# A change to a kernel

A Trainium2 kernel in Tile. Each change is traced through the code before it is run; then its result is given, and at the end why.

## The inputs

From the reference program:

~~~python
D_MODEL = 2048
BATCH = 1
SEQ = 256
DEPTH = 1
D_SSM = 1024
SSM_GROUP = 16
N_SSM_GROUPS = D_SSM // SSM_GROUP
SSM_STATE = 64
DT_MIN = 1e-3
DT_MAX = 1e-1
N_HEADS = 8
HEAD_DIM = 128
D_ATT = N_HEADS * HEAD_DIM
Q_BLOCK = 128
N_BRANCHES = 2
D_IN_PROJ = D_SSM + 3 * D_ATT + N_BRANCHES * D_MODEL
N_EXPERT_GROUPS = 4
EXPERTS_PER_GROUP = 8
N_EXPERTS = N_EXPERT_GROUPS * EXPERTS_PER_GROUP
TOP_K_IN_GROUP = 2
D_FF_EXPERT = 512
EPS = 1e-6
kernel_name = "hybrid_s5_stickbreaking_hmoe_block"
~~~

The reference program's inputs, by name, type and shape:

~~~text
x: float32 [1, 256, 2048]
attn_norm_g: float32 [1, 2048]
w_in: float32 [1, 2048, 8192]
lambda_re: float32 [1, 64, 64]
lambda_im: float32 [1, 64, 64]
log_dt: float32 [1, 64]
ssm_b_re: float32 [1, 64, 64, 16]
ssm_b_im: float32 [1, 64, 64, 16]
ssm_c_re: float32 [1, 64, 16, 64]
ssm_c_im: float32 [1, 64, 16, 64]
ssm_d: float32 [1, 1024]
w_glu: float32 [1, 1024, 1024]
q_norm_g: float32 [1, 128]
k_norm_g: float32 [1, 128]
w_branch_ssm: float32 [1, 1024, 2048]
w_branch_att: float32 [1, 1024, 2048]
w_out: float32 [1, 2048, 2048]
ffn_norm_g: float32 [1, 2048]
router_group_w: float32 [1, 2048, 4]
router_group_b: float32 [1, 4]
router_expert_w: float32 [1, 2048, 32]
router_expert_b: float32 [1, 32]
expert_w_gate: float32 [1, 32, 2048, 512]
expert_w_up: float32 [1, 32, 2048, 512]
expert_w_down: float32 [1, 32, 512, 2048]
~~~

## The kernel

This version passes the check below. Parts that the changes do not touch are left out, as marked.

~~~python
import math
from contextlib import ExitStack
import concourse.bass as bass
import concourse.tile as tile
from concourse import mybir
from concourse._compat import with_exitstack
from concourse.masks import make_identity
F32 = mybir.dt.float32
F32R = mybir.dt.float32r
I32 = mybir.dt.int32
AF = mybir.ActivationFunctionType
OP = mybir.AluOpType
AX = mybir.AxisListType
PSUM = bass.MemoryType.PSUM
P = 128
T = 256
D = 2048
EPS = 1e-6
NE = 32
CAP = 32
BIG = 1.0e4
U_LATE = (2, 1)
SHORT = 0.1
D_MERGE = 1
D_X2 = 2
D_ROUTE = 3
# ... lines 27 to 29 left out
U_TR = 3
W0 = 22
SIN_AT = 13
HOLD = 8
X2_AT = 24
TAILB = (24, 24, 0, 0)
LSPLIT = 512
NEG = -1.0e30
MAGIC = 12582912.0
WARM = (36, 8)
class Meter:
    def __init__(self, eng, load, key):
        self.eng, self.load, self.key = eng, load, key
    def __getattr__(self, name):
        f = getattr(self.eng, name)
        def call(out, *args, **kw):
# ... lines 46 to 48 left out
            if self.key == "vec":
                fast = name in ("tensor_scalar", "tensor_copy")
                size = n
                if name == "tensor_reduce":
                    size = 1
                    for d in args[0].shape[1:]:
                        size *= d
                t = 0.065 + size * (0.00055 if fast else 0.00105) + (SHORT if n <= 40 else 0.0)
            elif self.key == "act":
                t = 0.1 + n * 0.00085
            elif name == "transpose":
                t = 0.11
            elif args[1].dtype == F32R:
                t = max(n, 256) / 2400.0
            else:
                t = 4 * n / 2400.0 * (out.shape[0] / 128.0)
                if out.shape[0] == P and n <= 256:
                    t += 0.107
            self.load[self.key] += t
# ... lines 68 to 70 left out
def hybrid_block(ctx, tc, A, out):
    nc = tc.nc
    load = {"vec": 0.0, "act": 0.0, "pe": 0.0}
    vec = Meter(nc.vector, load, "vec")
    act = Meter(nc.scalar, load, "act")
    pe = Meter(nc.tensor, load, "pe")
    sp, pool = nc.sync, nc.gpsimd
    U = {i: ctx.enter_context(tc.tile_pool(name=f"u{i}", bufs=1)) for i in range(11) if i != 6}
    def unit(i, shape, dt, name):
        return U[i].tile(shape, dt, name=name, tag="u")
    def slot(h, shape, dt, name):
        return hp.tile(shape, dt, name=name, tag=f"h{h}")
    cp = ctx.enter_context(tc.tile_pool(name="cp", bufs=1))
    wctx = ExitStack()
    cq = wctx.enter_context(tc.tile_pool(name="cq", bufs=1))
    wp = wctx.enter_context(tc.tile_pool(name="wp", bufs=3))
    hp = wctx.enter_context(tc.tile_pool(name="hp", bufs=1))
    pacc = ctx.enter_context(tc.tile_pool(name="pacc", bufs=4, space=PSUM))
    pbg = ctx.enter_context(tc.tile_pool(name="pbg", bufs=2, space=PSUM))
    ctx.enter_context(tc.manual_schedule())
    def acc_tile(name="acc"):
        return pacc.tile([P, 512], F32, name=name, tag="acc")
    def bg_tile(k):
        return pbg.tile([P, 512], F32, name="bg" + "ab"[k], tag="bg" + "ab"[k])
    blocks = []
    def add_block(src, nk, begin, mm, fin):
        blocks.append((src, nk, begin, mm, fin))
    subs = []
    raw_t, hl_t = {}, {}
    def dma(i):
        if i >= len(subs):
            return
        src, s = subs[i][:2]
        raw_t[i] = wp.tile([P, 2, 512], F32, name="raw", tag="raw")
        sp.dma_start(raw_t[i], src[:, 2 * s:2 * s + 2, :])
    def split(i):
        if i >= len(subs):
            return
        raw = raw_t.pop(i)
        h = wp.tile([P, 2, 512], F32R, name="wh", tag="wh")
        l = wp.tile([P, 2, 512], F32R, name="wl", tag="wl")
        act.copy(h, raw)
        vec.tensor_tensor(l, raw, h, op=OP.subtract)
        hl_t[i] = (h, l)
# ... lines 115 to 117 left out
    g1 = cq.tile([P, 16], F32, name="g1")
    small = cq.tile([P, 3, 32], F32, name="lamdt")
    cq.tile([P, 88], F32, name="level")
    dsk = cq.tile([P, 16], F32, name="dsk")
    qkg = cq.tile([P, 2], F32, name="qkg")
    g2 = cp.tile([P, 16], F32, name="g2")
    wrg = cq.tile([P, 16, 36], F32, name="wrg")
    rbias = cp.tile([P, 36], F32, name="rbias")
    ones = cp.tile([P, P], F32, name="ones")
    vec.memset(ones, 1.0)
    tiny = cq.tile([P, 1], F32, name="tiny")
    act.activation(tiny, ones[:, 0:1], AF.Copy)
    ident = cp.tile([P, P], F32, name="ident")
    make_identity(nc, ident)
    uge = cq.tile([P, P], F32, name="uge")
    pool.affine_select(out=uge, in_=ones, pattern=[[-1, P]], compare_op=OP.is_ge, fill=0.0,
                       base=0, channel_multiplier=1)
    ult = cp.tile([P, P], F32, name="ult")
    pool.affine_select(out=ult, in_=ones, pattern=[[1, P]], compare_op=OP.is_gt, fill=0.0,
                       base=0, channel_multiplier=-1)
    nmask = cq.tile([P, P], F32, name="nmask")
    pool.memset(nmask, 0.0)
    pool.affine_select(out=nmask, in_=nmask, pattern=[[1, P]], compare_op=OP.is_gt, fill=NEG,
                       base=0, channel_multiplier=-1)
    dmask = cq.tile([P, 32], F32, name="dmask")
    pool.memset(dmask, 0.0)
    for i in range(4):
        pool.affine_select(out=dmask, in_=dmask, pattern=[[-1, 32]], compare_op=OP.not_equal, fill=1.0,
                           base=-32 * i, channel_multiplier=1)
    iota = cp.tile([P, 32], F32, name="iota")
    pool.iota(iota, pattern=[[1, 32]], base=0, channel_multiplier=0, allow_small_or_imprecise_dtypes=True)
    eidx = cp.tile([P, 1], F32, name="eidx")
    pool.iota(eidx, pattern=[[1, 1]], base=0, channel_multiplier=1, allow_small_or_imprecise_dtypes=True)
    iotan = cp.tile([P, 32], F32, name="iotan")
    vec.tensor_scalar(iotan, iota, -BIG, None, op0=OP.add)
    desc = cp.tile([P, 8], F32, name="desc")
    vec.tensor_scalar(desc, iota[:, 0:8], -1.0, 8.0, op0=OP.mult, op1=OP.add)
    def rsqrt(y, v, t):
        act.activation(t, v, AF.Sqrt)
        vec.reciprocal(y, t)
        vec.tensor_tensor(t, y, y, op=OP.mult)
        vec.tensor_tensor(t, t, v, op=OP.mult)
        vec.tensor_scalar(t, t, -0.5, 1.5, op0=OP.mult, op1=OP.add)
        vec.tensor_tensor(y, y, t, op=OP.mult)
    rstd = cq.tile([P, 2], F32, name="rstd")
    rstdp = cq.tile([P, 2], F32, name="rstdp")
# ... lines 164 to 167 left out
    prog = {"step": 0}
    def b_orient(src, nk, lh, ll, fin, flag=None, par=False):
        st = {}
        def begin():
            if flag:
                need(flag)
            st["a"] = [acc_tile() for _ in range(2)]
        def mm(s, h, l):
            last = s == nk // 2 - 1
            for t01 in ((0,), (1,)) if last else ((0, 1),):
                for x, w in ((lh, h), (ll, h), (lh, l)):
                    for kk in range(2):
                        k = 2 * s + kk
                        for t in t01:
                            tt = slice(t, T, 2) if par else slice(t * P, t * P + P)
                            pe.matmul(st["a"][t], x(k)[:, tt], w[:, kk], start=(k == 0 and w is h and x is lh),
                                      stop=(k == nk - 1 and w is l))
        add_block(src, nk, begin, mm, lambda: fin(st["a"]))
    def a_orient(src, nk, rh, rl, fin, banks, flag=None):
        st = {}
        def begin():
            if flag:
                need(flag)
            st["a"] = banks()
        def mm(s, h, l):
            for x, w in ((rh, h), (rl, h), (rh, l)):
                for kk in range(2):
                    k = 2 * s + kk
                    for m in range(4):
                        pe.matmul(st["a"][m][:, 0:T], w[:, kk, m * P:m * P + P], x(k),
                                  start=(k == 0 and w is h and x is rh), stop=(k == nk - 1 and w is l))
        add_block(src, nk, begin, mm, lambda: fin(st["a"]))
    acc4 = lambda: [acc_tile() for _ in range(4)]
    def u_fin(n):
        return lambda a: later(U_LATE[n], lambda: u_out(n)(a))
    def u_out(n):
        def f(a):
            need("rstd")
            for t in range(2):
                act.activation(uP[:, 16 * n:16 * n + 16, t], a[t].rearrange("p (g h) -> p g h", h=32), AF.Copy,
                               scale=rstdp[:, t:t + 1])
            for c in range(2):
                later(U_TR + c, lambda c=c: u_tr(2 * n + c))
        return f
    def u_tr(c):
        ps = bg_tile(c % 2)
        for i in range(4):
            b = 4 * c + i
            pe.transpose(ps[:, P * i:P * i + P], uP[:, 2 * b:2 * b + 2].rearrange("p g t h -> p (g t h)"), ident)
        act.copy(uS[:, 4 * c:4 * c + 4], ps.rearrange("p (i c) -> p i c", i=4))
        if c == 3:
            prog["u"] = True
    for n in range(2):
        b_orient(A["win"][n], 16, lambda k: xh[:, k], lambda k: xl[:, k], u_fin(n), par=True)
    nu = len(blocks)
    S = {}
    def qkv_fin(which, half):
        def f(a):
            if which == 0 and half == 0:
                S["vq"] = unit(9, [P, 4, 1024], F32, "vq")
                S["qk"] = unit(3, [P, 2, 2, 1024], F32, "qk")
            if which == 2 and half == 0:
                S["v"] = S["vq"][:, 0:2]
            for t in range(2):
                dst = (S["v"][:, t] if which == 2 else S["qk"][:, which, t])[:, 512 * half:512 * half + 512]
                act.activation(dst, a[t], AF.Copy, scale=rstd[:, t:t + 1])
            prog[("qkv", which, half)] = True
        return f
    for which in range(3):
        for half in range(2):
            b_orient(A["win"][2 + 2 * which + half], 16, lambda k: xh[:, k], lambda k: xl[:, k], qkv_fin(which, half))
    def gate_fin(which, n):
        def f(a):
            if n == 0:
                need("qkT" if which == 1 else "att")
                S["gate", which] = unit(3 if which == 1 else 4, [P, 2, D], F32, f"gate{which}")
            for t in range(2):
                act.activation(S["gate", which][:, t, 512 * n:512 * n + 512], a[t], AF.Sigmoid,
                               scale=rstd[:, t:t + 1])
        return f
    for n in range(4):
        b_orient(A["win"][12 + n], 16, lambda k: xh[:, k], lambda k: xl[:, k], gate_fin(1, n))
    YA = {}
    def att_fin(n):
        def f(a):
            c = slice(512 * n, 512 * n + 512)
            for t in range(2):
                g = S["gate", 1][:, t, c]
                vec.tensor_tensor(g, a[t], g, op=OP.mult)
        return f
# ... lines 258 to 261 left out
    def glu_fin(n):
        def f(a):
            if n == 0:
                ys = unit(7, [P, 2, 8, T], F32R, "ys")
                S["ys"] = (ys[:, 0], ys[:, 1])
            for m in range(4):
                b = 4 * n + m
                act.activation(uT[:, b], a[m][:, 0:T], AF.Sigmoid)
                vec.tensor_tensor(uT[:, b], uT[:, b], yT[:, b], op=OP.mult)
            for m in range(0, 4, 2):
                b = slice(4 * n + m, 4 * n + m + 2)
                act.copy(S["ys"][0][:, b], uT[:, b])
                vec.tensor_tensor(S["ys"][1][:, b], uT[:, b], S["ys"][0][:, b], op=OP.subtract)
        return f
    for n in range(2):
        a_orient(A["wglu"][n], 8, lambda k: S["z"][0][:, k], lambda k: S["z"][1][:, k], glu_fin(n), acc4, "z")
    def ssm_fin(n):
        def f(a):
            c = slice(512 * n, 512 * n + 512)
            if n == 0:
                S["m"] = [unit(j, [P, 2, 8, T], F32R, f"m{j}") for j in (1, 0)]
            for t in range(2):
                g = S["gate", 0][:, t, c]
                m = S["gate", 1][:, t, c]
                vec.tensor_tensor(g, a[t], g, op=OP.mult)
                vec.tensor_tensor(m, m, g, op=OP.add)
            for t in range(2):
                later(D_MERGE, lambda t=t: merge_tr(n, t))
        return f
    def merge_tr(n, t):
        ps = bg_tile(t)
        for i in range(4):
            k = 4 * n + i
            pe.transpose(ps[:, P * i:P * i + P], S["gate", 1][:, t, P * k:P * k + P], ident)
        tt = slice(P * t, P * t + P)
        pv = ps.rearrange("p (i c) -> p i c", i=4)
        ks = slice(4 * (n % 2), 4 * (n % 2) + 4)
        m = S["m"][n // 2]
        act.copy(m[:, 0, ks, tt], pv)
        vec.tensor_tensor(m[:, 1, ks, tt], pv, m[:, 0, ks, tt], op=OP.subtract)
    for n in range(4):
        b_orient(A["wbs"][n], 8, lambda k: S["ys"][0][:, k], lambda k: S["ys"][1][:, k], ssm_fin(n))
    ssq = cp.tile([P, 2, 4], F32, name="ssq")
    def out_fin(n):
        def f(a):
            c = slice(512 * n, 512 * n + 512)
            x2 = S["x2"]
            if n == 0:
                S["xt2"] = {}
                S["lg"] = [bg_tile(1), bg_tile(1)]
            for t in range(2):
                vec.tensor_tensor(x2[:, t, c], x2[:, t, c], a[t], op=OP.add)
            for t in range(2):
                later(D_X2 if n < 3 else 1, lambda t=t: x2_tr(n, t))
            for t in range(2):
                later(D_ROUTE if n < 3 else 2, lambda t=t: route_mm(n, t))
        return f
    def x2_tr(n, t):
        ps = bg_tile(0)
        for i in range(4):
            k = 4 * n + i
            pe.transpose(ps[:, P * i:P * i + P], S["x2"][:, t, P * k:P * k + P], ident)
        xt = S["xt2"][n, t] = slot((2 * n + t) % 4, [P, 4, P], F32, "xt2")
        act.copy(xt, ps.rearrange("p (i c) -> p i c", i=4))
        junk = slot(4 + (2 * n + t) % 4, [P, 512], F32, "junk")
        xs = S["x2"][:, t, 512 * n:512 * n + 512]
        if n < 3:
            act.activation(junk, xs, AF.Square, accum_out=ssq[:, t, n:n + 1])
            if n == 2 and t == 1:
                act.activation(tiny, ones[:, 0:1], AF.Sqrt)
        else:
            vec.scalar_tensor_tensor(junk, xs, 1.0, xs, op0=OP.mult, op1=OP.mult, accum_out=ssq[:, t, n:n + 1])
    def route_mm(n, t):
        for i in range(4):
            k = 4 * n + i
            pe.matmul(S["lg"][t][:, 0:36], S["xt2"][n, t][:, i], wrg[:, k], start=(k == 0), stop=(k == 15))
# ... lines 338 to 344 left out
    def x_one(k):
        act.activation(xh[:, k], xT[:, k], AF.Copy, scale=g1[:, k:k + 1])
        vec.scalar_tensor_tensor(xl[:, k], xT[:, k], g1[:, k:k + 1], xh[:, k], op0=OP.mult, op1=OP.subtract)
    def x_prep(k0):
        for k in range(k0, k0 + 2):
            x_one(k)
    def x_load(k0, k1):
        sp.dma_start(xT[:, k0:k1], A["xT"][:, k0:k1])
    raw0 = wp.tile([P, 2, 512], F32, name="raw", tag="raw")
    src0 = subs[0][0]
    nc.scalar.dma_start(g1, A["g1"])
    for k in range(2):
        x_load(k, k + 1)
        sp.dma_start(raw0[:, k], src0[:, k])
    dma(1)
    x_load(2, 4)
    dma(2)
    x_load(4, 8)
    wps = acc_tile()
    for _ in range(W0):
        pe.transpose(wps[:, 0:P], ident, ident)
    hl_t[0] = tuple(wp.tile([P, 2, 512], F32R, name=n, tag=n) for n in ("wh", "wl"))
    for k in range(2):
# ... lines 368 to 375 left out
    BC = unit(8, [P, 8, 32, 16], F32, "BC")
    def side_load(k):
        if k == 0:
            sp.dma_start(dsk, A["ssm_d"])
            sp.dma_start(qkg, A["qkg"])
            sp.dma_start(g2, A["g2"])
            sp.dma_start(rbias, A["rb"])
        elif k < 5:
            sp.dma_start(BC[:, k - 1], A["bc"][:, k - 1])
        else:
            sp.dma_start(wrg, A["wr"])
            prog["side"] = True
    rtmp = cq.tile([P, 3, 2, 2], F32, name="rtmp")
    xsq01 = slot(0, [P, 2, T], F32, "xsq01")
    xsq = [xsq01[:, 0], xsq01[:, 1], slot(1, [P, T], F32, "xsq2")]
    def init_stats():
        yield 0
        for at, j, red in ((4, 0, None), (6, 1, (0, 0, 8)), (9, 2, (1, 8, 12)), (12, 3, (2, 12, 16))):
            while prog["step"] < at:
                if prog["step"] == 2 and "sl" not in prog:
                    prog["sl"] = True
                    side_load(0)
                yield 0
# ... lines 399 to 405 left out
        side_load(5)
        ps = bg_tile(0)
        for o in range(2):
            for t in range(2):
                tt = slice(t, T, 2) if o else slice(P * t, P * t + P)
                for j in range(3):
                    pe.matmul(ps[:, 2 * o + t:2 * o + t + 1], xsq[j][:, tt], ones[:, 0:1], start=(j == 0), stop=(j == 2))
# ... lines 413 to 415 left out
        vec.tensor_copy(rstdp, rtmp[:, 0, 1])
        prog["rstd"] = True
        yield -1
        vec.tensor_tensor(wrg, wrg, g2[:, :, None].to_broadcast([P, 16, 36]), op=OP.mult)
        vec.tensor_scalar(qkg[:, 0:1], qkg[:, 0:1], float(P) ** -0.5, None, op0=OP.mult)
        yield 0.8
    coef = [cq.tile([P, 2, 2, 16], F32, name=f"coef{h}") for h in range(2)]
    prod = [cq.tile([P, 2, 2, 16], F32, name=f"prod{h}") for h in range(2)]
    def scan(Vs):
        at = [1, 1]
        while ("V", 0) not in prog:
            yield 0
        yield -1
        while min(at) < P:
            on = [h for h in range(2) if ("V", h) in prog and at[h] < P]
            for h in on:
                X, c = Vs[h], at[h]
# ... lines 433 to 439 left out
            if len(on) == 1:
                load["vec"] += 0.4
            yield 1 if on else 0
        prog["scan"] = True
    def ssm():
        SE = pool
# ... lines 446 to 448 left out
        smi = cq.tile([P, 32], I32, name="smi")
        cnt = [0]
        def new():
            cnt[0] += 1
            return sm[:, cnt[0] - 1]
        def tt(o, a, b, op, eng=SE):
            eng.tensor_tensor(o, a, b, op=op)
            return o
        def axpy(o, x, c, y):
            w = new()
            SE.tensor_scalar(w, x, c, None, op0=OP.mult)
            tt(o, w, y, OP.add)
        def mul(a, b, o=None):
            return tt(new() if o is None else o, a, b, OP.mult)
        def dexp(x, out):
            xc, n, r, p = new(), new(), new(), new()
# ... lines 465 to 489 left out
        BBD = unit(9, [P, 2, 32, 2, 32], F32, "BBD")
        CBD = unit(5, [P, 4, 32, 32], F32, "CBD")
        pool.memset(BBD.rearrange("p a b t c -> p (a b t c)"), 0.0)
        pool.memset(CBD.rearrange("p a b c -> p (a b c)"), 0.0)
        yield 0
        while prog["step"] < SIN_AT:
# ... lines 496 to 512 left out
        for h in range(2):
            hs = slice(16 * h, 16 * h + 16)
            SE.tensor_copy(coef[h][:, 0, 0], a2r[:, hs])
            SE.tensor_copy(coef[h][:, 0, 1], a2i[:, hs])
# ... lines 517 to 520 left out
        def bc(a):
            return a[:, :, None].to_broadcast([P, 32, 16])
        bre, bim, t1, t2 = (BC[:, 4 + i] for i in range(4))
        def diag(X, s, g):
            if X is BBD:
                return X[64 * g:64 * g + 64, s % 2, :, 1 - s // 2, 16 * g:16 * g + 16]
            return X[64 * g:64 * g + 64, s, :, 16 * g:16 * g + 16]
        def part(a, g):
            return a[64 * g:64 * g + 64]
        while "side" not in prog:
            yield 0
        Br, Bi, Cr, Ci = (BC[:, i] for i in range(4))
# ... lines 533 to 546 left out
        for g in range(2):
            act.copy(diag(BBD, 0, g), part(bre, g))
            tt(diag(CBD, 2, g), part(t1, g), part(tw[2], g), OP.subtract, vec)
        yield 0
        tt(t2, Cr, bc(ai), OP.mult, vec)
        for g in range(2):
            act.copy(diag(BBD, 1, g), part(bim, g))
            vec.scalar_tensor_tensor(diag(CBD, 3, g), part(t2, g), -1.0, part(tw[3], g), op0=OP.mult, op1=OP.subtract)
        yield 0
        tt(t1, bre, bc(ar), OP.mult, vec)
        for g in range(2):
            tt(diag(BBD, 2, g), part(t1, g), part(tw[0], g), OP.subtract, vec)
            act.copy(diag(CBD, 0, g), part(Cr, g))
        yield 0
        tt(t2, bim, bc(ar), OP.mult, vec)
# ... lines 562 to 565 left out
        BT = unit(4, [P, 16, 2, P], F32, "BT")
        for b in range(0, 16, 2):
            ps = bg_tile(b // 2 % 2)
            for i in range(2):
                for s in range(2):
                    pe.transpose(ps[:, T * i + P * s:T * i + P * s + P],
                                 BBD[:, s, 2 * (b + i):2 * (b + i) + 2].rearrange("p a t c -> p (a t c)"), ident)
            act.copy(BT[:, b:b + 2], ps.rearrange("p (i s c) -> p i s c", i=2, s=2))
            yield 0.7
        CB = cq.tile([P, 16, 32], F32, name="CB")
        vec.tensor_tensor(CB, dmask[:, None, :].to_broadcast([P, 16, 32]), dsk[:, :, None].to_broadcast([P, 16, 32]),
                          op=OP.mult)
        ps = bg_tile(1)
        for b in range(16):
            for i in range(2):
                for s in range(2):
                    pe.matmul(ps[64 * i:64 * i + 32, 32 * b:32 * b + 32], BBD[:, s, 2 * b + i, 1], CBD[:, s, 2 * b + i],
                              start=(s == 0), stop=(s == 1), tile_position=(0, 64 * i))
            if b % 8 == 7:
                yield 1.0
        for i in range(2):
            r = slice(64 * i, 64 * i + 32)
            vec.tensor_tensor(CB[r], CB[r], ps[r].rearrange("p (b c) -> p b c", b=16), op=OP.add)
        while "u" not in prog:
            yield 0
        yield 0
# ... lines 592 to 594 left out
        for b in range(8):
            tiles = [bg_tile(0), bg_tile(1)]
            for ri in range(2):
                for i in range(2):
                    r = slice(64 * i, 64 * i + 64)
                    for a in range(2):
                        pe.matmul(tiles[i][:, T * a + P * ri:T * a + P * ri + P], BT[r, 2 * b + a, ri], uS[r, 2 * b + a],
                                  start=True, stop=True, tile_position=(64 * i, 0))
            for i in range(2):
                src = tiles[i].rearrange("p (a r c) -> p r a c", a=2, r=2)
                j = 4 * (b % 4) + i
                act.copy(Vs[b // 4][:, :, j:j + 3:2], src)
            if b % 4 == 3:
                prog["V", b // 4] = True
            yield 0
        while "scan" not in prog:
            yield 0
        yield 0
        for b in range(8):
            pp = [bg_tile(0), bg_tile(0)]
            X = Vs[b // 4]
            for par in (1, 0):
                ps = pp[par]
                for si in range(3):
                    for j in range(4):
                        js = slice(32 * j, 32 * j + 32)
                        i = 4 * (b % 4) + j
                        r = 64 * (j % 2) + 32 * par
                        if si == 0:
                            pe.matmul(ps[js, 0:P], CB[r:r + 32, 2 * b + j // 2],
                                      uS[r:r + 32, 2 * b + j // 2], start=True, stop=False, tile_position=(r, 32 * j))
                        elif par == 1:
                            pe.matmul(ps[js, 0:P], CBD[:, si - 1, 4 * b + j], X[:, si - 1, i],
                                      start=False, stop=(si == 2), tile_position=(0, 32 * j))
                        else:
                            pe.matmul(ps[js, 1:P], CBD[:, 1 + si, 4 * b + j], X[:, si - 1, i, 0:P - 1],
                                      start=False, stop=(si == 2), tile_position=(0, 32 * j))
                act.copy(yT[:, b, par::2], ps[:, 0:P])
            prog["y", b] = True
            yield 0
    def gelu():
        while "scan" not in prog:
            yield 0
        while "att" not in prog:
            yield 0
        zz = unit(9, [P, 2, 8, T], F32R, "zz")
        S["z"] = (zz[:, 0], zz[:, 1])
        c0 = math.sqrt(2.0 / math.pi) * 0.044715
        stage = [0] * 4
        while min(stage) < 5:
            for p in range(4):
                y, w = yT[:, 2 * p:2 * p + 2], uT[:, 2 * p:2 * p + 2]
                k = stage[p]
                if k > 4 or ("y", 2 * p + 1) not in prog:
                    continue
                if k == 0:
# ... lines 651 to 653 left out
                elif k == 2:
                    act.activation(w, w, AF.Tanh, scale=c0)
                    vec.tensor_scalar(y, y, 0.5, None, op0=OP.mult)
                elif k == 3:
                    vec.scalar_tensor_tensor(y, w, 1.0, y, op0=OP.add, op1=OP.mult)
                    act.copy(S["z"][0][:, 2 * p:2 * p + 2], y)
                else:
                    vec.tensor_tensor(S["z"][1][:, 2 * p:2 * p + 2], y, S["z"][0][:, 2 * p:2 * p + 2], op=OP.subtract)
                stage[p] += 1
            yield 0
        prog["z"] = True
    hst = cq.tile([P, 3, 2, 2, 8], F32, name="hst")
    def attention():
        while ("qkv", 1, 1) not in prog:
            yield 0
        yield 0
# ... lines 670 to 686 left out
        QT = [slot(h, [P, 2, T], F32, f"qkT{h}") for h in range(8)]
        for h in range(8):
            ps = bg_tile(h % 2)
            for a in range(2):
                for t in range(2):
                    pe.transpose(ps[:, T * a + P * t:T * a + P * t + P], qk[:, a, t, P * h:P * h + P], ident)
            for a in range(2):
                act.activation(QT[h][:, a], ps[:, T * a:T * a + T], AF.Copy, scale=qkg[:, a:a + 1])
            yield 0.6
        prog["qkT"] = True
        while ("V", 1) not in prog:
            yield 0
        AT = unit(4, [P, 2, 2, 2, 3, P], F32, "AT")
        gens.insert(0, heads(QT, AT[:, 0], (0, 2)))
        gens.insert(1, heads(QT, AT[:, 1], (4, 6)))
    def heads(QT, at, firsts):
# ... lines 703 to 706 left out
        for h0 in firsts:
            for i in range(2):
                h = h0 + i
                ps = bg_tile(1)
                pe.matmul(ps[:, 0:T], QT[h][:, 1, 0:P], QT[h][:, 0], start=True, stop=True)
                pe.matmul(ps[:, T:T + P], QT[h][:, 1, P:T], QT[h][:, 0, P:T], start=True, stop=True)
                act.copy(zf[:, i, P:T], ps[:, P:T])
                vec.tensor_tensor(z[:, i, 0:3:2], ps[:, 0:384].rearrange("p (a b) -> p a b", a=3)[:, 0:3:2],
                                  nmask[:, None, :].to_broadcast([P, 2, P]), op=OP.add)
# ... lines 716 to 722 left out
            for i in range(2):
                ps = bg_tile(0)
                pe.matmul(ps[:, 0:T], uge, ef[:, i, 0:T], start=True, stop=False)
                pe.matmul(ps[:, P:T], ones, ef[:, i, T:384], start=False, stop=True)
                pe.matmul(ps[:, T:384], uge, ef[:, i, T:384], start=True, stop=True)
                vec.tensor_tensor(zf[:, i], zf[:, i], ps[:, 0:384], op=OP.subtract)
                yield 0
            act.activation(ef, zf, AF.Exp)
            yield EX1
            while ("qkv", 2, 1) not in prog:
                yield 0
            v = S["v"]
            ps = bg_tile(1)
            for i in range(2):
                vs = slice(P * (h0 + i), P * (h0 + i) + P)
                pe.matmul(ps[:, T * i:T * i + T], v[:, 0, vs], ef[:, i, 0:T], start=True, stop=False)
                pe.matmul(ps[:, T * i + P:T * i + T], v[:, 1, vs], ef[:, i, T:384], start=False, stop=True)
            for i in range(2):
                y = slot(h0 + i, [P, 2, T], F32R, f"ya{h0 + i}")
                act.copy(y[:, 0], ps[:, T * i:T * i + T])
                vec.tensor_tensor(y[:, 1], ps[:, T * i:T * i + T], y[:, 0], op=OP.subtract)
                YA[h0 + i] = (y[:, 0], y[:, 1])
            yield 0
        if len(YA) == 8:
            prog["att"] = True
    ring = [U[i] for i in (10, 8, 9, 2, 7, 4, 3, 1)]
    used = [0]
# ... lines 750 to 756 left out
    def load_piece():
        n = nextp[0]
        if n >= len(pieces):
            return
        j = n % 11 if n < 22 else (n - 22) % 10
        j += n >= 22 and j > 5
        if used[0] <= held.get(j, -1):
            return
        held[j] = n
        e, i = pieces[n]
        tl = ring[j].tile([P, 4, 1024], F32, name="ew", tag="u")
        src = A["wgu"][e][:, 4 * i:4 * i + 4] if i < 4 else A["wd"][e][:, 4 * i - 16:4 * i - 12]
        if n < 7:
            for k in range(4):
                ahead.append(lambda k=k: sp.dma_start(tl[:, k], src[:, k]))
        else:
            for c0, cw in (((0, 1024),) if n < len(pieces) - 1 else ((0, LSPLIT), (LSPLIT, 1024 - LSPLIT))):
                sp.dma_start(tl[:, :, c0:c0 + cw], src[:, :, c0:c0 + cw])
        ptile[e, i] = tl
        nextp[0] += 1
# ... lines 777 to 779 left out
    def later(d, f):
        pend.append((prog["step"] + d, f))
    def run_pend():
        k = 0
        while k < len(pend):
            if pend[k][0] <= prog["step"]:
                pend.pop(k)[1]()
            else:
                k += 1
    def need(flag):
        while flag not in prog:
            assert gens
            for g in list(gens):
                if next(g, None) is None:
                    gens.remove(g)
    SLACK = 1.0
    CREDIT = 1.0
    BURST = 1.0
# ... lines 798 to 801 left out
    for i in range(nsub):
# ... lines 803 to 805 left out
        dma(i + 5)
        if i < 12 and i % 2:
            x_prep(i + 3)
        if i % 2 == 0 and i < 8:
            x_load(i + 8, i + 10)
        if s == 0:
# ... lines 812 to 817 left out
        pe0 = load["pe"]
        for g in (gens[:1] if i < HOLD else list(gens)):
            while rest.get(g, 0) <= i:
                if load["pe"] > pe0 + BURST or load["vec"] > load["pe"] + SLACK or load["act"] > load["pe"] + SLACK:
# ... lines 822 to 830 left out
        if i == first_out - X2_AT:
            S["x2"] = unit(5, [P, 2, D], F32, "x2")
            for t in range(2):
                for c in range(2):
                    cs = slice(1024 * c, 1024 * c + 1024)
                    ahead.append(lambda t=t, cs=cs: sp.dma_start(S["x2"][:, t, cs], A["x"][t][:, cs]))
        if i >= first_out - X2_AT - 8 and (i % 2 == 0 or 0 <= i - first_out + X2_AT < 4):
            if not ahead and nextp[0] < 7:
                load_piece()
            if ahead:
# ... lines 841 to 848 left out
    rt = ctx.enter_context(tc.tile_pool(name="rt", bufs=1, reuse_waits="tile"))
    for i in range(3):
        ring.append(ctx.enter_context(tc.tile_pool(name=f"w{i}", bufs=1, reuse_waits="tile")))
    def keep_busy(n):
        ps = acc_tile()
        for _ in range(n):
            pe.transpose(ps[:, 0:P], ident, ident)
    keep_busy(WARM[0])
    r2 = cp.tile([P, 4, 2], F32, name="r2")
    vec.tensor_reduce(r2[:, 0], ssq, axis=AX.X, op=OP.add)
# ... lines 859 to 861 left out
    lg = rt.tile([P, 2, 36], F32, name="lgs")
    for t in range(2):
        vec.scalar_tensor_tensor(lg[:, t], S["lg"][t][:, 0:36], rs2[:, t:t + 1], rbias, op0=OP.mult, op1=OP.add)
    R1 = rt.tile([P, 2, 2], F32, name="R1")
    R4 = rt.tile([P, 9, 2, 4], F32, name="R4")
    R32 = rt.tile([P, 6, 2, 4, 8], F32, name="R32")
    OV = rt.tile([32, 35], F32, name="OV")
    oli = rt.tile([1, 33], I32, name="oli")
    def first_max(oh, x, m, one, wide):
        n, bc = x.shape[-1], lambda a: a.to_broadcast(list(x.shape))
        ds = desc[:, None, None, 8 - n:8] if wide else desc[:, None, 8 - n:8]
        ex = lambda a: bc(a[:, :, :, None] if wide else a[:, :, None])
        vec.tensor_reduce(m, x, axis=AX.X, op=OP.max)
        yield
        vec.tensor_tensor(oh, x, ex(m), op=OP.is_equal)
        yield
        vec.tensor_tensor(oh, oh, bc(ds), op=OP.mult)
        yield
        vec.tensor_reduce(one, oh, axis=AX.X, op=OP.max)
        yield
        vec.tensor_tensor(oh, oh, ex(one), op=OP.is_equal)
# ... lines 883 to 887 left out
    m1, m2 = R4[:, 2], R4[:, 3]
    for _ in zip(first_max(oh1, el, m1, R4[:, 4], True), first_max(oh_g, gl, R1[:, 0], R1[:, 1], False)):
        pass
    ohb = oh_g[:, :, :, None].to_broadcast([P, 2, 4, 8])
# ... lines 892 to 894 left out
    vec.scalar_tensor_tensor(el2, oh1, NEG, el, op0=OP.mult, op1=OP.add)
    for i, _ in enumerate(first_max(oh2, el2, m2, R4[:, 4], True)):
        if i < len(side):
            side[i]()
    vec.tensor_tensor(oh2, oh2, ohb, op=OP.mult)
    dif, w1, w2_ = R4[:, 5], R4[:, 6], R4[:, 7]
    vec.tensor_tensor(R32[:, 3], oh1, oh2, op=OP.add)
    vec.tensor_tensor(dif, m2, m1, op=OP.subtract)
    act.activation(dif, dif, AF.Exp)
    M = R32[:, 3].rearrange("p t g e -> p t (g e)")
    rk = bg_tile(1)
    pe.matmul(rk[:, 0:64], ult, R32[:, 3].rearrange("p t g e -> p (t g e)"), start=True, stop=False)
    pe.matmul(rk[:, 32:64], ones, M[:, 0], start=False, stop=True)
    keep_busy(WARM[1])
    gsum = R1[:, 1]
    vec.tensor_reduce(gsum, gx, axis=AX.X, op=OP.add)
# ... lines 911 to 913 left out
    G = R32[:, 2].rearrange("p t g e -> p t (g e)")
    Go = R32[:, 5].rearrange("p t g e -> p t (g e)")
    def gates():
        vec.tensor_scalar(w1, dif, 1.0, None, op0=OP.add)
        vec.tensor_tensor(w1, w1, gsum[:, :, None].to_broadcast([P, 2, 4]), op=OP.mult)
        vec.reciprocal(w1, w1)
        vec.tensor_tensor(w2_, w1, dif, op=OP.mult)
        vec.tensor_tensor(oh1, oh1, w1[:, :, :, None].to_broadcast([P, 2, 4, 8]), op=OP.mult)
        vec.tensor_tensor(oh2, oh2, w2_[:, :, :, None].to_broadcast([P, 2, 4, 8]), op=OP.mult)
        vec.tensor_tensor(R32[:, 2], oh1, oh2, op=OP.add)
        vec.scalar_tensor_tensor(Go, rank, float(CAP), G, op0=OP.is_ge, op1=OP.mult)
    def overflow():
        ps = bg_tile(1)
        for t in range(2):
            pe.matmul(ps[0:32, 0:1], M[:, t], ones[:, 0:1], start=(t == 0), stop=(t == 1))
        vec.tensor_scalar(OV[:, 0:1], ps[0:32, 0:1], float(CAP), None, op0=OP.is_gt)
        vec.tensor_tensor(OV[:, 33:34], OV[:, 0:1], eidx[0:32], op=OP.mult)
        pe.matmul(ps[0:32, 1:2], ult[0:32, 0:32], OV[:, 0:1], start=True, stop=True)
        vec.tensor_copy(OV[:, 34:35], ps[0:32, 1:2])
        vec.tensor_scalar(OV[:, 1:33], iota[0:32], OV[:, 34:35], OV[:, 33:34], op0=OP.is_equal, op1=OP.mult)
        pe.matmul(ps[0:1, 2:35], ones[0:32, 0:1], OV[:, 0:33], start=True, stop=True)
        vec.tensor_copy(oli, ps[0:1, 2:35])
    XY = unit(0, [P, 2, 16, P], F32, "XY")
    XB = XY[:, 0]
    Y4 = XY[:, 1].rearrange("p a b -> p (a b)")
    SC = [None, None]
    def gather(q):
        EQ = rt.tile([P, 2, 4, 32], F32, name="EQ")
        SL = rt.tile([P, 2, P], F32, name="SL")
        es = slice(4 * q, 4 * q + 4)
        EQf = EQ.rearrange("p t e c -> p t (e c)")
        def select(e0, e1):
            n = e1 - e0
            vec.tensor_tensor(EQ[:, :, e0:e1], slotv[:, :, 4 * q + e0:4 * q + e1][:, :, :, None].to_broadcast([P, 2, n, 32]),
                              iotan[:, None, None, :].to_broadcast([P, 2, n, 32]), op=OP.is_equal)
            cs = slice(32 * e0, 32 * e1)
            for t in range(2):
                vec.tensor_scalar(SL[:, t, cs], EQf[:, t, cs], rs2[:, t:t + 1], None, op0=OP.mult)
        def fetch(k0, n):
            ps = bg_tile(0)
            for i in range(n):
                for t in range(2):
                    pe.matmul(ps[:, P * i:P * i + P], x2[:, t, P * (k0 + i):P * (k0 + i) + P], SL[:, t],
                              start=(t == 0), stop=(t == 1))
            vec.tensor_tensor(XB[:, k0:k0 + n], ps[:, 0:P * n].rearrange("p (i c) -> p i c", i=n),
                              g2[:, k0:k0 + n, None].to_broadcast([P, n, P]), op=OP.mult)
        select(0, 4)
        for k0 in range(0, 16, 4):
            for d in range(0, 4, 2 if q == 0 and k0 == 0 else 4):
                fetch(k0 + d, 2 if q == 0 and k0 == 0 else 4)
            yield
        if q == 0:
            gates()
        vec.tensor_tensor(EQ, EQ, G[:, :, es][:, :, :, None].to_broadcast([P, 2, 4, 32]), op=OP.mult)
        ps = bg_tile(1)
        for t in range(2):
            pe.transpose(ps[:, P * t:P * t + P], EQf[:, t], ident)
        sc = rt.tile([P, T], F32, name="sc", tag=f"sc{q % 2}")
        act.copy(sc, ps[:, 0:T])
        SC[q % 2] = sc
        if q == 0:
            overflow()
    def gate_up(e, gen):
        q, i = divmod(e, 4)
        gu = acc_tile()
        for k4 in range(4):
            next(gen, None)
            if k4 == (1 if e == 0 else 0):
                next(gen, None)
            if e >= NE - 2:
                keep_busy(24)
            w = ptile[e, k4]
            for kk in range(4):
                k = 4 * k4 + kk
                for j in range(4):
                    pe.matmul(gu[32 * j:32 * j + 32, 0:T], XB[:, k, 32 * i:32 * i + 32], w[:, kk, T * j:T * j + T],
                              start=(k == 0), stop=(k == 15), tile_position=(0, 32 * j))
            used[0] += 1
            load_piece()
        for _ in gen:
            pass
        sg = rt.tile([P, P], F32, name="sg", tag=f"sg{e % 2}")
        act.activation(sg, gu[:, 0:P], AF.Silu)
        vec.tensor_tensor(sg, sg, gu[:, P:T], op=OP.mult)
        ht = bg_tile(1)
        pe.transpose(ht[:, 0:P], sg, ident)
        hT = rt.tile([P, P], F32, name="hT", tag=f"hT{e % 2}")
        act.copy(hT, ht[:, 0:P])
        return hT
    def down(e, hT, dn, c0, cw):
        i = e % 4
        w = ptile[e, 4 + c0 // 1024]
        n4 = cw // 4
        for j in range(4):
            for c in range(4):
                x0 = c0 % 1024 + n4 * c
                pe.matmul(dn[32 * c:32 * c + 32, c0 // 4:c0 // 4 + n4], hT[:, 32 * j:32 * j + 32],
                          w[:, j, x0:x0 + n4], start=(j == 0), stop=(j == 3), tile_position=(0, 32 * c))
        if (c0 + cw) % 1024 == 0:
            used[0] += 1
            load_piece()
        for c in range(4):
            act.copy(Y4[32 * i:32 * i + 32, c0 + n4 * c:c0 + n4 * c + n4], dn[32 * c:32 * c + 32, c0 // 4:c0 // 4 + n4])
    def scatter(q, n, ts=(0, 1)):
        if q == 0 and n == 0:
            S["acc"] = unit(3, [P, 2, D], F32, "accv")
        accv = S["acc"]
        c = slice(512 * n, 512 * n + 512)
        for t in ts:
            ps = acc_tile()
            pe.matmul(ps, SC[q % 2][:, P * t:P * t + P], Y4[:, c], start=True, stop=True)
            vec.tensor_tensor(accv[:, t, c], (x2 if q == 0 else accv)[:, t, c], ps, op=OP.add)
            if q == NE // 4 - 1:
                sp.dma_start(out[t][:, c], accv[:, t, c])
    while nextp[0] < 11:
        load_piece()
    for e in range(NE - 2):
        hT = gate_up(e, gather(e // 4) if e % 4 == 0 else iter(()))
        dn = acc_tile()
        for c0 in (0, 1024):
            down(e, hT, dn, c0, 1024)
            if e % 4 == 3:
                for n in range(c0 // 512, c0 // 512 + 2):
                    scatter(e // 4, n)
    pair = [(e, gate_up(e, iter(())), acc_tile()) for e in (NE - 2, NE - 1)]
    q = NE // 4 - 1
    keep_busy(TAILB[0])
    down(*pair[0], 0, 1024)
    keep_busy(TAILB[1])
    down(*pair[1], 0, 1024)
    scatter(q, 0)
    scatter(q, 1)
    keep_busy(TAILB[2])
    down(*pair[0], 1024, 1024)
    keep_busy(TAILB[3])
    down(*pair[1], 1024, LSPLIT)
    scatter(q, 2, (0,))
    down(*pair[1], 1024 + LSPLIT, 1024 - LSPLIT)
    scatter(q, 2, (1,))
    scatter(q, 3)
    accv = S["acc"]
    XO = unit(2, [P, 16, T], F32, "XO")
    WO = [unit(u, [P, 4, 1024], F32, f"WO{u}") for u in (4, 9, 7, 0)]
    hO = unit(8, [P, 2, 512], F32, "hO")
    hOT = unit(1, [P, 4, T], F32, "hOT")
    novr = nc.values_load(oli[0:1, 0:1], min_val=0, max_val=15)
    with tc.For_i(0, novr) as it:
        er = nc.values_load(oli[0:1, bass.ds(it + 1, 1)], min_val=0, max_val=NE - 1)
        gp = [acc_tile() for _ in range(4)]
        for k4 in range(4):
            sp.dma_start(WO[k4], A["wgu"][bass.ds(er, 1), :, 4 * k4:4 * k4 + 4, :].rearrange("a p k c -> p (a k) c"))
            for t in range(2):
                ps = bg_tile(0)
                for i in range(4):
                    k = 4 * k4 + i
                    pe.transpose(ps[:, P * i:P * i + P], x2[:, t, P * k:P * k + P], ident)
                vec.tensor_tensor(XO[:, 4 * k4:4 * k4 + 4, P * t:P * t + P], ps.rearrange("p (i c) -> p i c", i=4),
                                  g2[:, 4 * k4:4 * k4 + 4, None].to_broadcast([P, 4, P]), op=OP.mult)
            for i in range(4):
                k = 4 * k4 + i
                for t in range(2):
                    for hf in range(2):
                        pe.matmul(gp[2 * t + hf], XO[:, k, P * t:P * t + P], WO[k4][:, i, 512 * hf:512 * hf + 512],
                                  start=(k == 0), stop=(k == 15))
        for t in range(2):
            for hf in range(2):
                g4 = gp[2 * t + hf].rearrange("p (j s c) -> p j s c", j=2, s=2)
                h4 = hO[:, t, T * hf:T * hf + T].rearrange("p (j c) -> p j c", j=2)
                act.activation(h4, g4[:, :, 0], AF.Silu, scale=rs2[:, t:t + 1])
                vec.scalar_tensor_tensor(h4, g4[:, :, 1], rs2[:, t:t + 1], h4, op0=OP.mult, op1=OP.mult)
            ps = bg_tile(1)
            for j in range(4):
                pe.transpose(ps[:, P * j:P * j + P], hO[:, t, P * j:P * j + P], ident)
            vec.tensor_copy(hOT[:, :, P * t:P * t + P], ps.rearrange("p (j c) -> p j c", j=4))
        for j2 in range(2):
            sp.dma_start(WO[j2], A["wd"][bass.ds(er, 1), :, 4 * j2:4 * j2 + 4, :].rearrange("a p k c -> p (a k) c"))
        for t in range(2):
            for n in range(4):
                ps = acc_tile()
                for j in range(4):
                    pe.matmul(ps, hOT[:, j, P * t:P * t + P], WO[n // 2][:, j, 512 * (n % 2):512 * (n % 2) + 512],
                              start=(j == 0), stop=(j == 3))
                c = slice(512 * n, 512 * n + 512)
                vec.scalar_tensor_tensor(accv[:, t, c], ps, Go[:, t, bass.ds(er, 1)], accv[:, t, c],
                                         op0=OP.mult, op1=OP.add)
            sp.dma_start(out[t], accv[:, t])
def _layout(inputs):
    import numpy as np
    g = {k: np.asarray(v) for k, v in inputs.items()}
    c = np.ascontiguousarray
    def tiles(w):
        k, n = w.shape
        return c(w.reshape(k // P, P, n // 512, 512).transpose(2, 1, 0, 3))
    def pair(a):
        return a.reshape(32, 2, 64, -1).transpose(1, 2, 0, 3).reshape(P, 32, -1)
    x = g["x"].reshape(T, D)
    out = {
        "x": c(x.reshape(2, P, D)),
        "xT": c(x.T.reshape(16, P, T).transpose(1, 0, 2)),
        "g1": c(g["attn_norm_g"].reshape(16, P).T),
        "win": tiles(g["w_in"][0]),
        "lamdt": c(np.stack([pair(g["lambda_re"][0])[..., 0], pair(g["lambda_im"][0])[..., 0],
                             pair(np.repeat(g["log_dt"][0][:, None], 64, 1))[..., 0]], 1)),
        "bc": c(np.stack([pair(g["ssm_b_re"][0]), pair(g["ssm_b_im"][0]),
                          pair(g["ssm_c_re"][0].transpose(0, 2, 1)), pair(g["ssm_c_im"][0].transpose(0, 2, 1))], 1)),
        "ssm_d": c(np.repeat(g["ssm_d"].reshape(16, 2, 1, 32), 2, 2).reshape(16, P).T),
        "qkg": c(np.stack([g["q_norm_g"][0], g["k_norm_g"][0]], 1)),
        "wglu": tiles(g["w_glu"][0]),
        "wbs": tiles(g["w_branch_ssm"][0]),
        "wba": tiles(g["w_branch_att"][0]),
        "wout": tiles(g["w_out"][0]),
        "g2": c(g["ffn_norm_g"].reshape(16, P).T),
        "wr": c(np.concatenate([g["router_group_w"][0], g["router_expert_w"][0]], 1).reshape(16, P, 36).transpose(1, 0, 2)),
        "rb": c(np.broadcast_to(np.concatenate([g["router_group_b"][0], g["router_expert_b"][0]])[None], (P, 36))),
        "wgu": c(np.stack([g["expert_w_gate"][0].reshape(NE, 16, P, 4, P), g["expert_w_up"][0].reshape(NE, 16, P, 4, P)], 4)
# ... lines 1129 to 1132 left out
def kernel(**inputs):
    import concourse.bacc as _bacc
    import concourse.tile as _tile
    from concourse.bass_utils import run_bass_kernel_spmd as _run
    arrays = _layout(inputs)
    nc = _bacc.Bacc("TRN2", target_bir_lowering=False, num_devices=1, dynamic_dma_scratch_size=1024)
    aps = {n: nc.dram_tensor(n, a.shape, mybir.dt.from_np(a.dtype), kind="ExternalInput").ap() for n, a in arrays.items()}
    out = nc.dram_tensor("out", (2, P, D), F32, kind="ExternalOutput").ap()
    with _tile.TileContext(nc) as tc:
        hybrid_block(tc, aps, out)
    r = _run(nc, [arrays], core_ids=[0])
    return r.results[0]["out"].reshape(1, T, D)
~~~

## The check

Each version is built for the chip and then run in the instruction-level simulator with its race detector on. The run must end, and the outputs must be finite and agree with the reference within bounds. A version can fail by a data race, a semaphore race, a deadlock, NaN or inf, wrong values, a read of memory that it has not written, or a refusal by the build. The simulator fills memory that was never written with NaN and refuses most reads of bytes that still belong to an earlier tile. Tile gives a tile its slot at its first write; tiles of one tag take their slots in the order in which the code first writes them, while other ready work may be reordered; a deadlock over slots is found when the kernel is built.

## Change 1, to the kernel above

~~~diff
--- before.py
+++ after.py
@@ -1000,7 +1000,7 @@
         hT = rt.tile([P, P], F32, name="hT", tag=f"hT{e % 2}")
         act.copy(hT, ht[:, 0:P])
         return hT
-    def down(e, hT, dn, c0, cw):
+    def down(e, hT, dn, c0, cw, copy=True):
         i = e % 4
         w = ptile[e, 4 + c0 // 1024]
         n4 = cw // 4
@@ -1012,7 +1012,7 @@
         if (c0 + cw) % 1024 == 0:
             used[0] += 1
             load_piece()
-        for c in range(4):
+        for c in range(4) if copy else ():
             act.copy(Y4[32 * i:32 * i + 32, c0 + n4 * c:c0 + n4 * c + n4], dn[32 * c:32 * c + 32, c0 // 4:c0 // 4 + n4])
     def scatter(q, n, ts=(0, 1)):
         if q == 0 and n == 0:
@@ -1037,6 +1037,9 @@
                     scatter(e // 4, n)
     pair = [(e, gate_up(e, iter(())), acc_tile()) for e in (NE - 2, NE - 1)]
     q = NE // 4 - 1
+    SCr = rt.tile([P, T], F32, name="SCr")
+    for c in range(4):
+        act.copy(SCr[32 * c:32 * c + 32], SC[q % 2][96:128])
     keep_busy(TAILB[0])
     down(*pair[0], 0, 1024)
     keep_busy(TAILB[1])
@@ -1045,12 +1048,35 @@
     scatter(q, 1)
     keep_busy(TAILB[2])
     down(*pair[0], 1024, 1024)
-    keep_busy(TAILB[3])
-    down(*pair[1], 1024, LSPLIT)
-    scatter(q, 2, (0,))
-    down(*pair[1], 1024 + LSPLIT, 1024 - LSPLIT)
-    scatter(q, 2, (1,))
-    scatter(q, 3)
+    accv = S["acc"]
+    ends = {}
+    for n in (2, 3):
+        c = slice(512 * n, 512 * n + 512)
+        for t in range(2):
+            ps = ends[n, t] = acc_tile() if n == 2 else bg_tile(t)
+            if n == 3 and t == 1:
+                pe.matmul(ps, ident, accv[:, t, c], start=True, stop=False)
+            pe.matmul(ps, SC[q % 2][0:96, P * t:P * t + P], Y4[0:96, c], start=not (n == 3 and t == 1), stop=False)
+    for n in (2, 3):
+        c = slice(512 * n, 512 * n + 512)
+        e, hT, dn = pair[1]
+        if n == 3:
+            dn = acc_tile()
+        down(e, hT, dn, 512 * n, 512, copy=False)
+        yl = rt.tile([P, P], F32, name="yl", tag=f"sg{n % 2}")
+        act.copy(yl, dn[:, P * n:P * n + P])
+        for t in range(2):
+            ps = ends[n, t]
+            for g in range(4):
+                r = slice(32 * g, 32 * g + 32)
+                pe.matmul(ps[:, P * g:P * g + P], SCr[r, P * t:P * t + P], yl[r], start=False, stop=True,
+                          tile_position=(32 * g, 0))
+            if n == 3 and t == 1:
+                act.copy(accv[:, t, c], ps)
+                nc.scalar.dma_start(out[t][:, c], accv[:, t, c])
+            else:
+                vec.tensor_tensor(accv[:, t, c], accv[:, t, c], ps, op=OP.add)
+                sp.dma_start(out[t][:, c], accv[:, t, c])
     accv = S["acc"]
     XO = unit(2, [P, 16, T], F32, "XO")
     WO = [unit(u, [P, 4, 1024], F32, f"WO{u}") for u in (4, 9, 7, 0)]
~~~

### Trace

1. The diff, hunk by hunk.
- Hunk 1: `down` gains `copy=True`.
- Hunk 2: the four `act.copy` into `Y4` are skipped when `copy` is false.
- Hunk 3: new SBUF tile `SCr` [128, 256] fp32 in `rt`, written by four ScalarE copies from `SC[1][96:128]` (q = 7).
- Hunk 4 removes `keep_busy(TAILB[3])`, two `down` calls for expert 31 and `scatter(q, 2/3)`. It adds four PSUM tiles `ends` (tag `acc` twice, `bga`, `bgb`) and a new `dn` (tag `acc`) for n = 3. It also adds `yl` on tags `sg0`/`sg1`, K=96 matmuls, K=32 matmuls at `tile_position=(32 * g, 0)`, and one DMA on the ACT queue.

2. Do the `down` indices hold? For n = 2: c0 = 1024, cw = 512, n4 = 128. The output columns are `c0 // 4` = 256..384, and `yl` reads `dn[:, P * n:P * n + P]` = 256..384. For n = 3: c0 = 1536, output 384..512, read 384..512. Block c takes weight columns `x0 = c0 % 1024 + n4 * c`, so partitions 32c..32c+32 hold model columns 512n + 128c onward for the 32 slots of expert 31. All 128 partitions of those columns are written, with `start=(j == 0)` per quadrant. `used[0] += 1` fires at (1536 + 512) % 1024 = 0, as in the removed split with LSPLIT = 512.

3. Is the arithmetic the same? `sc` is the transpose of `EQf[:, t]`, so its partition is e·32 + slot and rows 96..128 belong to expert 31. `SCr[r]` holds that block in every quadrant. The matmul for g contracts `SCr[r, tokens]` with `yl[r]` into `ps[:, P * g:P * g + P]`, model columns 512n + 128g, matching step 2. `Y4[0:96, 1024:2048]` is written by experts 28 and 29 in the loop and by `down(*pair[0], 1024, 1024)` for expert 30. For n = 3, t = 1 the identity matmul seeds `accv`, so a plain copy back is right. The sum equals the old scatter.

4. Do the written-bits survive? Each `ends` tile gets `start=True` on its first matmul, which writes all 128 partitions × 512 columns and sets every bit. Later matmuls have `start=False` and add. The `start=True` matmuls of `down` target `dn`, a separate live tile and so a separate bank. In `pair[1]`'s `dn`, the start clears bits for columns 0..256 as well, but those were already copied out and nothing adds to them again.

5. Do the `acc` slots suffice with `bufs=4`? First-write order from the pair onward:
- busy(TAILB[0] = 24), dn30, busy(TAILB[1] = 24), dn31.
- Four scatter tiles for n = 0 and 1.
- `keep_busy(TAILB[2])` with 0 creates a tile that is never written, as in the passing code.
- `ends[2,0]`, `ends[2,1]`, then the new dn.

At the new dn, the busy and scatter tiles have finished. dn30's last readers are the copies of `down(*pair[0], 1024, 1024)`. dn31 is last read by `yl` at n = 2, and `ends[2,*]` by the n = 2 adds. At most dn30, dn31 and two `ends` are live together, which is four. The fifth needs one release, and dn30's copies depend on nothing later. No cycle arises. `ends[3,0]` and `ends[3,1]` take `bga` and `bgb`, two slots each. The earlier holders of `bgb`, the `ht` tiles, have been read by `act.copy(hT, ...)`, and those of `bga`, the `fetch` tiles, by the `vec.tensor_tensor` into `XB`.

6. Do the `yl` tags collide? n = 2 uses `sg0`, last read by the transpose for expert 30. n = 3 uses `sg1`, last read for expert 31. Both reads precede the new writes and the shape [P, P] is equal. `hT` for expert 31 sits on tag `hT1` and stays live. `SCr` adds 1 KiB per partition; the SBUF total cannot be formed because allocations are left out.

7. Are the operands legal? The ScalarE copy from partitions 96..128 to 32c has the form of the existing `Y4` copy, a 32-partition move between quadrant starts, now with an SBUF source. The Trainium skill does not say that this is refused. For the K=32 matmuls, the Trainium skill, "TensorE: Matmul & The Clock Gate", requires the row position to match the operands' start partition at 0/32/64/96 and the column position to match the output start. `SCr[r]` and `yl[r]` start at 32g and `ps` at 0, so this is met. The K=96 operands start at partition 0. The vector add takes one PSUM input.

8. Do the four K=32 matmuls conflict in PSUM? Take n = 2, t = 0, bank of `ends[2,0]`:
- g = 0: row tile 0, columns 0..128, partitions 0..128.
- g = 1: row tile 32, columns 128..256, partitions 0..128.
- g = 2: row tile 64, columns 256..384.
- g = 3: row tile 96, columns 384..512.

`ps` is one [128, 512] fp32 tile, 2048 bytes per partition, one bank. All four matmuls write all four quadrants of that bank, from four row tiles of one tiling mode, issued back to back. The Trainium skill, "PSUM — Partial Sum Buffer", states that different row tiles cannot access the same bank at once and that software must synchronise them. It adds that such writes into one bank × quadrant raise the collision error, and that a different address within the bank does not help.

9. Does anything separate them? Their inputs `SCr` and `yl` are complete once `act.copy(yl, ...)` ends, so g = 1 waits on nothing that g = 0 has not already passed. The four output column ranges are disjoint, so no data dependency links them. No instruction, wait or manual edge stands between them in the code. Tile gives two TensorE writes queue order only, and matmuls in distinct row groups run concurrently, starting a few nanoseconds apart, so queue order does not keep them apart.

10. How does the passing code treat row tiles? In the V stage it gives each row tile its own bank: `tiles[i]` with `tile_position=(64 * i, 0)`. In the y stage the `si == 0` matmuls use differing rows in one `ps`, but each writes only `ps[js]`, its own quadrant. The new loop has neither separation: same bank, same quadrants. The conflict recurs for (2,1), (3,0) and (3,1).

11. Remaining places. The removed scatters carried the adds and stores for columns 1024..2048, and all four (n, t) pairs still update `accv` and store `out[t][:, c]`. The ACT-queue DMA is a plain fp32 copy that follows `act.copy` on `accv` through Tile's tracking. The later `sp.dma_start(out[t], accv[:, t])` in the loop overlaps it in DRAM from another queue, and Tile tracks that write order by access history.

12. Weighing. Values, bits, slots and tags close in steps 2 to 6. The first fault is the unordered row-tile writes of steps 8 and 9, present on every schedule, first at n = 2, t = 0, g = 1. A refusal by the build, for this pattern or for the extra 1 KiB, would come earlier but is only possible. The forecast is a PSUM bank conflict reported as a data race.

Verdict before the run: it fails with a data race (chance of passing: 17 in 100).

### Result

The version failed with a data race.

~~~text
PsumBankConflict: PSUM bank conflict (core 0): PE WRITE(acc_10886) and the earlier PE WRITE(acc_10886) both use PSUM bank 0, partitions 0-31, and nothing orders them: the earlier instruction is PE instruction #6814 and engine PE is only synchronized with PE instructions through #6813. PSUM collision: two Tensor Engine matmuls from different row tiles (stationary operands at SBUF partitions 0 and 32, tiling mode 32x128) write the same PSUM bank quadrant (partitions 0-127 and 0-127) without ordering. The PE array runs different row tiles of one tiling mode concurrently; on trn2 this is NRT error 1004 (PSUM_COLLISION) at 4 or more fp32 columns per matmul and silently wrong sums at 1-2 columns.
Prior Instruction I-10913 :  PE Matmult wait:S[Activation_49]>=739 out=[dt.float32@acc_10886_set:[[512, 128], [1, 128]]] in=[dt.float32@yl_10911_set:[[128, 32], [1, 128]], dt.float32@SCr_10754_set:[[256, 32], [1, 128]]] start_tensor_calc=False stop_tensor_calc=True tile_size=(32, 128) tile_position=(0, 0) 
Current Instruction I-10914 :  PE Matmult out=[dt.float32@acc_10886_set+128:[[512, 128], [1, 128]]] in=[dt.float32@yl_10911_set+4096:[[128, 32], [1, 128]], dt.float32@SCr_10754_set+8192:[[256, 32], [1, 128]]] start_tensor_calc=False stop_tensor_calc=True tile_size=(32, 128) tile_position=(32, 0) 
~~~

## Trying a fix

Steps 8 and 9 found this fault: I-10913 and I-10914 are g = 0 and g = 1 at n = 2, t = 0, row tiles 0 and 32 writing partitions 0-127 of acc_10886. This repair puts all four writes on one row tile without changing their sums.

~~~diff
--- before.py
+++ after.py
@@ -1038,7 +1038,8 @@
     pair = [(e, gate_up(e, iter(())), acc_tile()) for e in (NE - 2, NE - 1)]
     q = NE // 4 - 1
-    SCr = rt.tile([P, T], F32, name="SCr")
+    SCr = unit(10, [P, 4, T], F32, "SCr")
+    vec.memset(SCr.rearrange("p g t -> p (g t)"), 0.0)
     for c in range(4):
-        act.copy(SCr[32 * c:32 * c + 32], SC[q % 2][96:128])
+        act.copy(SCr[32 * c:32 * c + 32, c], SC[q % 2][96:128])
     keep_busy(TAILB[0])
     down(*pair[0], 0, 1024)
@@ -1069,7 +1070,5 @@
             ps = ends[n, t]
             for g in range(4):
-                r = slice(32 * g, 32 * g + 32)
-                pe.matmul(ps[:, P * g:P * g + P], SCr[r, P * t:P * t + P], yl[r], start=False, stop=True,
-                          tile_position=(32 * g, 0))
+                pe.matmul(ps[:, P * g:P * g + P], SCr[:, g, P * t:P * t + P], yl, start=False, stop=True)
             if n == 3 and t == 1:
                 act.copy(accv[:, t, c], ps)
~~~

Each matmul now contracts all 128 partitions from row tile 0; zeros in SCr[:, g] remove the other three blocks, and yl is fully written and finite. SCr needs 4 KiB, placed in unit 10, whose last expert piece is likely number 182, read by gate_up for expert 30. The risks are that count, which rests on the left-out pieces list, and the n = 3 path, which the first fault kept from running. Chance of passing: 85 in 100.

The patched version stopped with an error in the simulator.

~~~text
RuntimeError: I-10915: start=False matmul into acc_10887 outside an open accumulation group in that PSUM bank (none started, already stopped, or the data belongs to another group): missing start=True?
~~~

### A second try, on top of the first

The first fault is gone: no bank conflict is reported. One that it hid now shows. The memset adds one instruction, so by count acc_10887 is the former acc_10886, ends[2,0], and I-10915 is g = 1 at t = 0. The K=96 matmul into ends[2,0] opens the group with start=True, stop=False. In the added loop, g = 0 then carries stop=True, which closes the group in that bank; g = 1 has start=False and finds none open. The change wrote stop=True on all four. A start=True on g = 1 would overwrite its columns and lose the sum of the first three experts, so the stop must instead come only on g = 3. The same line serves (2,1), (3,0) and (3,1), so all four tiles are mended.

~~~diff
--- before.py
+++ after.py
@@ -1070,5 +1070,5 @@
             ps = ends[n, t]
             for g in range(4):
-                pe.matmul(ps[:, P * g:P * g + P], SCr[:, g, P * t:P * t + P], yl, start=False, stop=True)
+                pe.matmul(ps[:, P * g:P * g + P], SCr[:, g, P * t:P * t + P], yl, start=False, stop=(g == 3))
             if n == 3 and t == 1:
                 act.copy(accv[:, t, c], ps)
~~~

Each tile now has one group: opened over 512 columns, added to four times, closed at g = 3 before its read. The attention code already closes a group with a matmul over part of its columns and reads the rest, so columns 0 to 383 should be readable. No tile, slot or byte is added. The n = 3 adds and the ACT store have still not run, which keeps some doubt. Chance of passing: 88 in 100.

The patched version passed the check.

The run confirms both steps: row tile 0 throughout, and one stop at `g == 3`. The patch cures the fault; it gives up four concurrent row tiles for K=128 products that are three quarters zeros. It was not run on a chip. "Added to four times" is false for `ends[3, 1]`, which gets five adds after its `ident` seed. Piece 182 rested on the left-out `pieces`; the run does not show that number.

## Why change 1 failed

The deciding rule is in the Trainium skill, "PSUM — Partial Sum Buffer": different row tiles of one tiling mode must not write one bank × quadrant at once, and software must order them. Before the change, `scatter` wrote each tile with one K=128 matmul, so no second row tile existed there.

By that page a chip would raise the collision too: error 1004 at 4 or more columns, and these matmuls write 128 (not run).

The second fault has another rule. For matmuls issued as in this kernel, the simulator keeps an accumulation group open in a bank, on the partitions that the group writes, from `start=True` to `stop=True` and refuses a `start=False` matmul outside it, so one stop belongs on the last matmul of the group. By the same page `last_mm` has no observable effect on hardware: the bits stay set, and a chip would still have added. The second refusal was therefore the check's rule and not a wrong sum on a chip.

The trace in hindsight. The forecast was right. Steps 8 and 9 decided it.

Settled doubts: the build accepted the row-tiled pattern, the ScalarE copies from `SC[q % 2][96:128]` and the extra 1 KiB of `SCr` in `rt`. The patched version takes `SCr` from unit 10 instead, and its 4 KiB fit there.

Step 11 relied on Tile ordering the DRAM stores to `out` across queues. The patched version keeps those lines and the slot order of step 5, and its pass supports the first in the simulator only and the second when the kernel is built; whether the overflow loop of step 11 ran is not shown.

The trace named no second fault. Step 4 followed the written-bits through `start` and did not look at the four `stop=True` flags, which the simulator refused once the row tiles were gone.

To carry over. When a change issues matmuls with different row values in `tile_position` and nothing that orders them, check whether their outputs share a PSUM bank and a 32-partition quadrant. Disjoint columns and queue order do not keep row tiles of one tiling mode apart. For the simulator, check also that only the last matmul of the group carries the stop.
